# One AdaLN-modulated layer with two SwiGLU FFNs and an SSD-retention mixer

A Trainium2 kernel in Tile, and a series of changes to it. Each change is traced through the code, then its result is given.

The kernel runs one layer over 256 tokens and 1024 features, held feature-major as eight tiles of 128 partitions. Weights and activations are split into a high and a low F32R half, and three matmuls per product accumulate in PSUM. The opening block `ep` runs under a manual schedule: it broadcasts the conditioning row, puts its Silu into `cb`, forms shift and scale columns by dot products in `ada_dots`, sums the squared features in `stat`, and feeds `first_mms` one `kt` at a time. Later pools hold the rest of FFN1, the mixer and FFN2. Waits between engines and DMA queues are generated from the tracked reads and writes of each tile, and tiles of one tag rotate through `bufs` slots.

## The inputs

The reference program's inputs, by name, type and shape:

~~~text
x: float32 [1, 256, 1024]
c: float32 [1, 1024]
positions: int32 [1, 256]
ada_w: float32 [1, 1024, 9216]
ada_b: float32 [1, 9216]
norm_ffn1_w: float32 [1, 1024]
ffn1_w_in: float32 [1, 1024, 5632]
ffn1_w_out: float32 [1, 2816, 1024]
norm_mix_w: float32 [1, 1024]
mix_w_in: float32 [1, 1024, 13344]
mix_gate_b: float32 [1, 2048]
ssd_conv_w: float32 [1, 4, 3072]
ssd_conv_b: float32 [1, 3072]
ssd_dt_bias: float32 [1, 32]
ssd_a_log: float32 [1, 32]
ssd_d: float32 [1, 32]
ssd_norm_w: float32 [1, 2048]
ret_norm_w: float32 [1, 2048]
w_br_ssd: float32 [1, 2048, 1024]
w_br_ret: float32 [1, 2048, 1024]
mix_w_out: float32 [1, 1024, 1024]
norm_ffn2_w: float32 [1, 1024]
ffn2_w_in: float32 [1, 1024, 5632]
ffn2_w_out: float32 [1, 2816, 1024]
norm_final_w: float32 [1024]
~~~

## The kernel

This version passes the check below. Parts that the changes do not touch are left out, as marked.

~~~python
import math
from contextlib import ExitStack
import numpy as np
import concourse.bacc as bacc
import concourse.bass as bass
import concourse.tile as tile
from concourse import mybir
from concourse._compat import with_exitstack
from concourse.bass_utils import run_bass_kernel_spmd
F32 = mybir.dt.float32
F32R = mybir.dt.float32r
I32 = mybir.dt.int32
AF = mybir.ActivationFunctionType
ALU = mybir.AluOpType
P = 128
T = 256
D = 1024
KD = D // P
FFN = 2816
NF = FFN // P
DI = 2048
NH = 32
EPS = 1e-6
N_MOD = 9
C_Z, C_XS, C_B, C_C, C_DT = 0, 2048, 4096, 4608, 5120
C_Q, C_K, C_V, C_G, C_GS, C_GR = 5152, 6176, 7200, 9248, 11296, 12320
MIX_IN = 13344
V_N1, V_N2, V_N3, V_AB = 0, 8, 16, 24
V_CW, V_CB = 96, 192
V_GB, V_SN, V_RN = 216, 232, 248
V_DS, V_DTB, V_AL = 264, 280, 312
N_VEC = 344
U_ROW = 320
HALVES_AT = {"still": (6, 1056), "alike": (48, 1072)}
K_TRI, K_M = 0, 128
K_INV, K_SGN = 256, 257
N_CONST = 258
H_ID, H_N1, H_AB = KD * T, KD * T + P, KD * T + P + KD
N_HEAD = H_AB + 2 * KD
STAGE_BUFS = 4
HALF_BUFS = 4
SLOTS = 17
WIDE_BUFS = 5
F1 = 8
ORDER = (
# ... lines 46 to 55 left out
def constants():
    c = np.zeros((P, N_CONST), np.float32)
    i = np.arange(P)
    c[:, K_TRI:K_TRI + P] = i[:, None] <= i[None, :]
    c[:, K_M:K_M + P] = 1.0 / D
    c[:, K_INV] = 10000.0 ** (-(i % 64) / 64.0)
    c[:, K_SGN] = np.where(i < 64, -1.0, 1.0)
    lg = np.log1p(-np.exp2(-5.0 - np.arange(8)))
    rel = np.arange(T)[None, :] - i[:, None]
    dm = np.where(rel >= 0, np.exp(lg[:, None, None] * np.maximum(rel, 0)), 0.0) * P ** -0.5
    dm = np.ascontiguousarray(dm.transpose(1, 0, 2).reshape(P, 8 * T)).astype(np.float32)
    return c, dm
@with_exitstack
def layer(ctx: ExitStack, tc: tile.TileContext, a, out, packing):
    nc = tc.nc
    pe, act, dve = nc.tensor, nc.scalar, nc.vector
    cst = ctx.enter_context(tc.tile_pool(name="cst", bufs=1))
    wp = ctx.enter_context(tc.tile_pool(name="wp", bufs=1))
    sp = ctx.enter_context(tc.tile_pool(name="sp", bufs=1))
    dp = ctx.enter_context(tc.tile_pool(name="dp", bufs=1, space=bass.MemoryType.DRAM))
    pp = ctx.enter_context(tc.tile_pool(name="pp", bufs=4, space=bass.MemoryType.PSUM))
    pm = ctx.enter_context(tc.tile_pool(name="pm", bufs=4, space=bass.MemoryType.PSUM))
    for tag, n, bufs in (("am", KD, 2), ("g", KD, 2), ("eb", 4, 1), ("gap", 8, 1)):
        sp.tile([P, n], F32, tag=tag, name=tag, bufs=bufs)
    uid = [0]
    def nm(s):
        uid[0] += 1
        return f"{s}_{uid[0]}"
    def proj_ps():
        return pp.tile([P, 2, T], F32, tag="proj", name=nm("proj"))
    def misc_ps():
        return pm.tile([P, 512], F32, tag="misc", name=nm("misc"))
    def stage():
        return wp.tile([P, 2048], F32, tag="wst", name=nm("wst"), bufs=STAGE_BUFS)
    used = {}
    def fetch(st, w, lay):
        n, at_ = st.shape[1], used.get(w, 0)
        used[w] = at_ + P * n
        packing.append((w, at_, n, lay))
        nc.sync.dma_start(st, a[w][at_:at_ + P * n].rearrange("(p n) -> p n", p=P))
    def load(w, r0, nk, c0, ncol):
        st = stage()[:, :nk * ncol]
        fetch(st, w, lambda m: m[r0:r0 + nk * P, c0:c0 + ncol].reshape(nk, P, ncol)
              .transpose(1, 0, 2))
        return st.rearrange("p (k n) -> p k n", k=nk)
    def weight_halves(kind="still"):
        t = wp.tile([P, 2048 + 64], F32R, tag="wh", name=nm("wh"), bufs=HALF_BUFS)
        return tuple(t[:, at_:at_ + 1024] for at_ in HALVES_AT[kind])
    def half(v, kind="still"):
        nk, n = v.shape[1], v.shape[2]
        hi, lo = weight_halves(kind)
        hi = hi[:, :nk * n].rearrange("p (k n) -> p k n", k=nk)
        lo = lo[:, :nk * n].rearrange("p (k n) -> p k n", k=nk)
        act.copy(hi, v)
        dve.tensor_tensor(lo, v, hi.bitcast(F32), ALU.subtract)
        return hi, lo
    def split_into(hi, lo, src):
        cast = act.copy(hi, src).ins
        return cast, dve.tensor_tensor(lo, src, hi.bitcast(F32), ALU.subtract).ins
    def mm3(o, l, r, first, last, skip=False, turned=False):
        if turned:
            pe.matmul(o, l[1], r[0], start=False, stop=False, skip_group_check=skip)
            pe.matmul(o, l[0], r[0], start=False, stop=False, skip_group_check=skip)
            pe.matmul(o, l[0], r[1], start=False, stop=False, skip_group_check=skip)
            return
        pe.matmul(o, l[0], r[0], start=first, stop=False, skip_group_check=skip)
        pe.matmul(o, l[0], r[1], start=False, stop=False, skip_group_check=skip)
        pe.matmul(o, l[1], r[0], start=False, stop=last, skip_group_check=skip)
    def at(pair, *idx):
        return pair[0][idx], pair[1][idx]
    def wide_at(u, kt):
        return u[2][:, kt, :], u[3][:, kt, :]
    al = slice(None)
    k = cst.tile([P, N_CONST], F32, name="k")
    head = cst.tile([P, N_HEAD], F32, name="head")
    h = head[:, :KD * T].rearrange("p (f t) -> p f t", f=KD)
    ident = head[:, H_ID:H_ID + P]
    triu = k[:, K_TRI:K_TRI + P]
    mean_m = k[:, K_M:K_M + P]
    ones = cst.tile([P, P], F32, name="ones")
    dve.memset(ones, 1.0)
    epsc = cst.tile([P, 1], F32, name="epsc")
    dve.memset(epsc, EPS)
    phase = {"load": None, "uses": []}
    def table(name):
        ins = act.preload_act_table_set(name).ins
        for u_ in phase["uses"]:
            tc.add_manual_dep(ins, u_.name, mybir.DependencyInfo(
                mybir.DependencyClass.NoSync, mybir.DependencyReason.DATA), reason="table order")
        phase.update(load=ins, uses=[])
    def lookup(*args, **kw):
        with tc.issue_after(phase["load"]):
            phase["uses"].append(act.activation(*args, **kw).ins)
    col = cst.tile([P, N_VEC], F32, name="col")
    cb = cst.tile([P, D], F32, name="cb")
    raw = cst.tile([P, N_MOD, KD], F32, name="raw")
    modc = cst.tile([P, N_MOD, KD], F32, name="modc")
    rope_c = cst.tile([P, T], F32, name="ropec")
    rope_s = cst.tile([P, T], F32, name="ropes")
    def ada_dots(st, j, f0):
        for i in range(st.shape[1]):
            dve.scalar_tensor_tensor(st[:, i, :], st[:, i, :], 1.0, cb, ALU.mult, ALU.mult,
                                     accum_out=raw[:, j, f0 + i:f0 + i + 1])
    def ada_rows(st, j, f0):
        n = st.shape[1] // D
        fetch(st, "ada_w", lambda m: m[:, j * D + f0 * P:j * D + (f0 + n) * P].T
              .reshape(n, P, D).transpose(1, 0, 2))
        return st.rearrange("p (f k) -> p f k", f=n)
    ada_room = [stage]
    def ada_piece(j, k2):
        ada_dots(ada_rows(ada_room[0](), j, 2 * k2), j, 2 * k2)
        if k2 == KD // 2 - 1:
            dve.tensor_tensor(modc[:, j, :], raw[:, j, :],
                              col[:, V_AB + j * KD:V_AB + (j + 1) * KD], ALU.add)
    ada_todo = [(j, k2) for j in (2, 4, 3, 5, 7, 6, 8) for k2 in range(KD // 2)]
    def ada_next(*which):
        if ada_todo and (not which or ada_todo[0][0] in which):
            ada_piece(*ada_todo.pop(0))
    def rstd(parts, mean):
        ps = misc_ps()
        for i, s in enumerate(parts):
            pe.matmul(ps[:, :T], mean, s, start=i == 0, stop=i == len(parts) - 1)
        rs = sp.tile([P, T], F32, tag="rs", name=nm("rs"), bufs=2)
        t = sp.tile([P, T], F32, tag="rt", name=nm("rt"), bufs=2)
        lookup(rs, ps[:, :T], AF.Ln, bias=epsc)
        lookup(rs, rs, AF.Exp, scale=-0.5)
        dve.tensor_tensor(t, rs, rs, ALU.mult)
        dve.scalar_tensor_tensor(t, ps[:, :T], EPS, t, ALU.add, ALU.mult)
        dve.tensor_scalar(t, t, -0.5, 1.5, ALU.mult, ALU.add)
        dve.tensor_tensor(rs, rs, t, ALU.mult)
        return rs
    def new_u():
        full = [sp.tile([P, KD, U_ROW], F32R, tag=n, name=nm(n), bufs=1) for n in ("uh", "ul")]
        return tuple(t[:, :, :T] for t in full) + tuple(t[:, :, :T + 2] for t in full)
    def u_tile(u, f, t, jsh):
        sh = modc[:, jsh, f:f + 1]
        act.activation(u[0][:, f, :], t, AF.Identity, bias=sh)
        dve.scalar_tensor_tensor(u[1][:, f, :], t, sh, u[0][:, f, :].bitcast(F32),
                                 ALU.add, ALU.subtract)
    sums = []
    def square_add(f):
        if f == 0:
            sums[:] = [sp.tile([P, T], F32, tag="ssum", name=nm("ssum"), bufs=1)]
            act.activation(sums[0], h[:, f, :], AF.Square)
            return
        sq = sp.tile([P, T], F32, tag="sq", name=nm("sq"), bufs=2)
        act.activation(sq, h[:, f, :], AF.Square)
        if f < KD - 1:
            dve.tensor_tensor(sums[0], sums[0], sq, ALU.add)
        else:
            sums.append(sq)
    def scale_col(vn, jsc):
        am = sp.tile([P, KD], F32, tag="am", name=nm("am"), bufs=2)
        dve.scalar_tensor_tensor(am, modc[:, jsc, :], 1.0, col[:, vn:vn + KD], ALU.add, ALU.mult)
        return am
    ready = []
    def modulated(ha, u, jsh, w, cols, at_kt=1, c_next=None):
# ... lines 213 to 224 left out
        b = sp.tile([P, 4], F32, tag="eb", name=nm("eb"), bufs=1)
# ... lines 226 to 229 left out
    def early_project(w, cols, u, at_kt, between):
        sts = [load(w, 0, KD, c0, 256) for c0 in cols]
        ps = [proj_ps().rearrange("p f t -> p (f t)") for _ in range(2)]
        ps += [misc_ps() for _ in range(2)]
        for kh in range(2):
            hv = [half(st[:, 4 * kh:4 * kh + 4, :]) for st in sts]
# ... lines 236 to 244 left out
    def pair_halves(w, c0):
        st = load(w, 0, KD, c0, 256)
        return [half(st[:, :, f * P:(f + 1) * P]) for f in range(2)]
    def pair_project(w, c0, u, ready=None):
        st = None if ready else load(w, 0, KD, c0, 256)
        ps = proj_ps()
        for f in range(2):
            hv = ready[f] if ready else half(st[:, :, f * P:(f + 1) * P])
            for kt in range(KD):
                mm3(ps[:, f, :], at(hv, al, kt), at(u, al, kt), kt == 0, kt == KD - 1,
                    turned=kt == 4)
        return ps
    def swiglu(fp, pg, pu, ah, alo, f0):
        n = pg.shape[1]
        s = fp.tile([P, 2, T], F32, tag="s", name=nm("s"), bufs=2)[:, :n, :]
        lookup(s, pg, AF.Silu)
        dve.tensor_tensor(s, s, pu, ALU.mult)
        return split_into(ah[:, f0:f0 + n, :], alo[:, f0:f0 + n, :], s)[1]
    def residual(jg, factor, am, ha, u, jsh):
        g = sp.tile([P, KD], F32, tag="g", name=nm("g"), bufs=2)
        dve.tensor_scalar(g, modc[:, jg, :], factor, None, ALU.mult)
        def shift():
            split_into(u[2][:, :, T:], u[3][:, :, T:],
                       modc[:, jsh, :].unsqueeze(2).broadcast_to([P, KD, 2]))
        def done(f, ps):
            if f == KD - 2:
                shift()
            dve.scalar_tensor_tensor(h[:, f, :], ps, g[:, f:f + 1], h[:, f, :], ALU.mult, ALU.add)
            square_add(f)
            act.activation(ha(f), h[:, f, :], AF.Copy, scale=am[:, f:f + 1])
            act.activation(u[0][:, f, :], h[:, f, :], AF.Copy, scale=am[:, f:f + 1])
            dve.tensor_tensor(u[1][:, f, :], ha(f), u[0][:, f, :].bitcast(F32), ALU.subtract)
        return done
    def contract(w, nk, acts, done, each=lambda: None):
        for f2 in range(KD // 2):
            ps = [proj_ps(), proj_ps()]
            for k0 in range(0, nk, 8):
                kn = min(8, nk - k0)
                st = load(w, k0 * P, kn, f2 * 256, 256)
                for f in range(2):
                    hv = half(st[:, :, f * P:(f + 1) * P])
                    for kt in range(kn):
                        mm3(ps[f][:, 0, :], at(hv, al, kt), acts(k0 + kt),
                            k0 + kt == 0, k0 + kt == nk - 1, turned=kt == 4)
                    if k0 + kn == nk:
                        done(f2 * 2 + f, ps[f][:, 0, :])
                each()
    w1 = "ffn1_w_in"
    with (tc.tile_pool(name="ep", bufs=1) as ep,
          tc.manual_schedule(engines={e.engine for e in (pe, act, dve, nc.sync)})):
        table("silu_and_others")
        crow = ep.tile([1, D], F32, name="crow")
        nc.sync.dma_start(crow, a["c"])
        for queue, c0, c1 in ((act, 0, 4 * T), (nc.sync, 4 * T, N_HEAD)):
            queue.dma_start(head[:, c0:c1], a["head"][:, c0:c1])
        def ada01(kt):
            st = ep.tile([P, 2 * D], F32, tag="ada", name=nm("ada"), bufs=4)
            return [ada_rows(st[:, i * D:(i + 1) * D], 1 - i, kt) for i in range(2)]
        def w01(kt):
            st = stage()
            parts = ((0,), (1,)) if kt == 0 else ((0, 1),)
            for js in parts:
                fetch(st[:, js[0] * F1 * P:(js[-1] + 1) * F1 * P], w1, lambda m, js=js: np.stack(
                    [m[kt * P:(kt + 1) * P, j * FFN:j * FFN + F1 * P] for j in js], axis=1))
            return st.rearrange("p (j n) -> p j n", j=2)
        def warm(n):
            ps = misc_ps()
            for i in range(n):
                pe.matmul(ps[:, :P], ones, ones, start=True, stop=True)
        sts, wst = [], []
        for kt in range(3):
            sts.append(ada01(kt))
            wst.append(w01(kt))
        mean1 = ep.tile([P, P], F32, name="mean1")
        dve.memset(mean1, 1.0 / D)
        bn1 = ep.tile([P, KD], F32, name="bn1")
        cps, stat = [misc_ps() for _ in range(2)], misc_ps()
        for q in range(2):
            pe.matmul(cps[q], ones[0:1, :], crow[:, q * 512:(q + 1) * 512], start=True, stop=True)
        for i in range(2):
            f0 = 4 * i
            sq = ep.tile([P, 4, T], F32, tag="sq2", name=nm("sq2"), bufs=2)
            act.activation(sq[:, 0:2, :], h[:, f0:f0 + 2, :], AF.Square)
            lookup(cb[:, i * 512:(i + 1) * 512], cps[i], AF.Silu)
            dve.tensor_tensor(sq[:, 2:4, :], h[:, f0 + 2:f0 + 4, :], h[:, f0 + 2:f0 + 4, :], ALU.mult)
            dve.tensor_tensor(sq[:, 0:2, :], sq[:, 0:2, :], sq[:, 2:4, :], ALU.add)
            if i == 1:
                dve.tensor_tensor(sq[:, 0, :], sq[:, 0, :], sq[:, 1, :], ALU.add)
            for f in range(2 - i):
                for tt in range(2):
                    pe.matmul(stat[:, tt * P:(tt + 1) * P], sq[:, f, tt * P:(tt + 1) * P], mean1,
                              start=i == f == tt == 0, stop=i == tt == 1, skip_group_check=True)
        warm(1)
        u = new_u()
        am = sp.tile([P, KD], F32, tag="am", name=nm("am"), bufs=2)
        def halves(kt):
            return tuple(zip(*[weight_halves() for _ in range(2)]))
        def highs(kt, hw, j):
            act.copy(hw[0][j], wst[kt][:, j, :])
        def lows(kt, hw, j):
            dve.tensor_tensor(hw[1][j], wst[kt][:, j, :], hw[0][j].bitcast(F32), ALU.subtract)
        def scale_col1(kt):
            act.activation(am[:, kt:kt + 1], raw[:, 1, kt:kt + 1], AF.Identity,
                           bias=bn1[:, kt:kt + 1], scale=head[:, H_N1 + kt:H_N1 + kt + 1])
        def shift_col1(kt):
            act.activation(modc[:, 0, kt:kt + 1], raw[:, 0, kt:kt + 1], AF.Identity,
                           bias=head[:, H_AB + kt:H_AB + kt + 1])
        def normed(kt, rb):
            xn = ep.tile([P, T], F32, tag="xn", name=nm("xn"), bufs=2)
            dve.scalar_tensor_tensor(xn, h[:, kt, :], am[:, kt:kt + 1], rb, ALU.mult, ALU.mult)
            return xn
        def u_high(kt, xn):
            act.activation(u[0][:, kt, :], xn, AF.Identity, bias=modc[:, 0, kt:kt + 1])
        def u_low(kt, xn):
            dve.scalar_tensor_tensor(u[1][:, kt, :], xn, modc[:, 0, kt:kt + 1],
                                     u[0][:, kt, :].bitcast(F32), ALU.add, ALU.subtract)
        def first_mms(kt, hw):
            tiles = [(j, f) for j in range(2) for f in range(F1)]
            if kt == KD - 1:
                tiles.sort(key=lambda jf: jf[1] // 2)
            for w, x in ((0, 0), (0, 1), (1, 0)):
                for j, f in tiles:
                    pe.matmul(banks[f // 2][j][:, f % 2, :], hw[w][j][:, f * P:(f + 1) * P],
                              u[x][:, kt, :], start=kt == w == x == f % 2 == 0,
                              stop=kt == KD - 1 and w == f % 2 == 1, skip_group_check=True)
        ada_dots(sts[0][0], 1, 0)
        dve.scalar_tensor_tensor(bn1, head[:, H_AB + KD:H_AB + 2 * KD], 1.0,
                                 head[:, H_N1:H_N1 + KD], ALU.add, ALU.mult)
        r = ep.tile([P, 2], F32, name="r2")
        table("sqrt_and_others")
        lookup(r, stat[:, 0:T:P], AF.Sqrt, bias=epsc)
        hw = halves(0)
        scale_col1(0)
        highs(0, hw, 0)
        dve.reciprocal(r, r)
        ps = misc_ps()
        for c in range(2):
            pe.matmul(ps[:, c * P:(c + 1) * P], r[:, c:c + 1].broadcast_to([P, P]), ident,
                      start=True, stop=True)
        warm(3)
        ada_dots(sts[0][1], 0, 0)
        xn = normed(0, ps[:, :T])
        shift_col1(0)
        u_high(0, xn)
        highs(0, hw, 1)
        rb = ep.tile([P, T], F32, name="rb")
        act.copy(rb, ps[:, :T])
        table("silu_and_others")
        lows(0, hw, 0)
        u_low(0, xn)
        lows(0, hw, 1)
        banks = [[pool() for _ in range(2)] for pool in (proj_ps, proj_ps)]
        banks += [[misc_ps().rearrange("p (f t) -> p f t", f=2) for _ in range(2)] for _ in range(2)]
        for kt in range(KD):
            if kt + 3 < KD:
                sts.append(ada01(kt + 3))
                wst.append(w01(kt + 3))
            if kt + 1 < KD:
                hw_next = halves(kt + 1)
                ada_dots(sts[kt + 1][0], 1, kt + 1)
                scale_col1(kt + 1)
                highs(kt + 1, hw_next, 0)
                ada_dots(sts[kt + 1][1], 0, kt + 1)
                xn = normed(kt + 1, rb)
                shift_col1(kt + 1)
                u_high(kt + 1, xn)
                highs(kt + 1, hw_next, 1)
                lows(kt + 1, hw_next, 0)
                u_low(kt + 1, xn)
                lows(kt + 1, hw_next, 1)
            first_mms(kt, hw)
            hw = hw_next
    with tc.tile_pool(name=nm("fp"), bufs=1, reuse_waits="tile") as fp:
        ah = fp.tile([P, NF, T], F32R, name=nm("ah"))
        alo = fp.tile([P, NF, T], F32R, name=nm("al"))
        nT = fp.tile([P, KD, T], F32, name="nT")
        ada_room[0] = lambda: fp.tile([P, 2 * D], F32, tag="ada", name=nm("ada"), bufs=3)
# ... lines 422 to 425 left out
        swiglu(fp, banks[3][0], banks[3][1], ah, alo, 6)
        nc.sync.dma_start(col, a["vecs"])
        nc.sync.dma_start(k, a["consts"])
        for p2 in range(4, NF // 2):
            f0 = 2 * p2
            pg = pair_project(w1, f0 * P, u, ready if p2 == 4 else None)
            pu = pair_project(w1, FFN + f0 * P, u)
            swiglu(fp, pg, pu, ah, alo, f0)
            ada_next(2, 4)
            if p2 == 8:
                posi = fp.tile([P, T], I32, name="posi")
                nc.sync.dma_start(posi, a["positions"].broadcast_to([P, T]))
                wk = fp.tile([P, 3, T], F32, name="wk")
                ang, rn, rr = wk[:, 0, :], wk[:, 1, :], wk[:, 2, :]
# ... lines 440 to 447 left out
                for dst, quarter in ((rope_s, 0.0), (rope_c, 0.25)):
                    dve.tensor_scalar(rn, ang, 1 / (2 * math.pi), quarter, ALU.mult, ALU.add)
                    dve.tensor_scalar(rn, rn, magic, None, ALU.add)
                    dve.tensor_scalar(rn, rn, magic, None, ALU.subtract)
                    dve.scalar_tensor_tensor(rr, rn, -c1, ang, ALU.mult, ALU.add)
                    dve.scalar_tensor_tensor(rr, rn, -c2, rr, ALU.mult, ALU.add)
# ... lines 454 to 456 left out
                    dve.tensor_scalar(rr, rr, pi_lo, -pi_lo, ALU.min, ALU.max)
                    lookup(dst, rr, AF.Sin)
                dve.tensor_scalar(rope_s, rope_s, k[:, K_SGN:K_SGN + 1], None, ALU.mult)
        table("natural_log_exp_and_others")
# ... lines 461 to 467 left out
    with tc.tile_pool(name="mx", bufs=1, reuse_waits="tile") as mx:
        def slot(shape, dt=F32, name="s"):
            return mx.tile(shape, dt, tag="slot", name=nm(name), bufs=SLOTS)
        def slot2():
            return slot([P, 4, T], F32R), slot([P, 4, T], F32R)
        def small(shape, tag, bufs=1):
            return mx.tile(shape, F32, tag=tag, name=nm(tag), bufs=bufs)
        def wide(shape, dt=F32):
            return mx.tile(shape, dt, tag="m", name=nm("m"), bufs=WIDE_BUFS)
# ... lines 477 to 480 left out
        rows = dp.tile([2, NH, P], F32, name="rows")
        def conv_pair(f0, dst):
            ps = pair_project(w_in, C_XS + f0 * P, u)
            t = mx.tile([P, 2, T], F32, tag="cv", name=nm("cv"), bufs=2)
            for f in range(2):
                def wc(tap):
                    i = V_CW + tap * 24 + f0 + f
                    return col[:, i:i + 1]
                act.activation(t[:, f, :], ps[:, f, :], AF.Identity,
                               bias=col[:, V_CB + f0 + f:V_CB + f0 + f + 1], scale=wc(3))
                for sh in (1, 2, 3):
                    dve.scalar_tensor_tensor(t[:, f, sh:], ps[:, f, :T - sh], wc(3 - sh),
                                             t[:, f, sh:], ALU.mult, ALU.add)
            lookup(dst, t, AF.Silu)
        table_of = {"e": "natural_log_exp_and_others", "s": "silu_and_others",
                    "g": "sigmoid_and_others"}
        now = ["e"]
        def need(t):
            if now[0] != t:
                now[0] = t
                table(table_of[t])
        dt, av = small([P, 2, NH], "dt"), small([P, 2, NH], "av")
        x2 = [2, NH]
        def dt_tile():
# ... lines 505 to 509 left out
            for kt in range(KD):
                uh, ul = at(u, al, kt)
                if kt:
                    pe.matmul(ps[:NH, 0, :], wd[:, kt, :NH], ul, start=False, stop=False)
                pe.matmul(ps[:2 * NH, 0, :], wd[:, kt, :], uh, start=kt == 0, stop=kt == KD - 1)
                if not kt:
                    pe.matmul(ps[:NH, 0, :], wd[:, kt, :NH], ul, start=False, stop=False)
            work = wide([P, 12, NH])
            both, ahead = work[:2 * NH, 10], work[:, 11]
            dve.tensor_tensor(both, ident[:2 * NH, :NH], ident[:2 * NH, NH:2 * NH], ALU.add)
            dtr = wide([2 * NH, T])
            act.copy(dtr, ps[:2 * NH, 0, :])
            ps = misc_ps()
            for c in range(2):
                pe.matmul(ps[:, c * NH:(c + 1) * NH], dtr[:, c * P:(c + 1) * P], both,
                          start=True, stop=True)
            v, e, s1, s2, pl = (work[:, 2 * i:2 * i + 2] for i in range(5))
            dve.tensor_tensor(v, ps[:, :64].rearrange("p (c h) -> p c h", c=2),
                              dtb.unsqueeze(1).broadcast_to([P] + x2), ALU.add)
            act.activation(e, v, AF.Abs)
            lookup(ahead, col[:, V_AL:V_AL + NH], AF.Exp)
            lookup(e, e, AF.Exp, scale=-1.0)
            dve.tensor_scalar(s1, e, 2.0, None, ALU.add)
            dve.reciprocal(s1, s1)
# ... lines 534 to 540 left out
            dve.scalar_tensor_tensor(dt, pl, 2.0, v, ALU.mult, ALU.add)
            dve.scalar_tensor_tensor(av, dt, -1.0, ahead.unsqueeze(1).broadcast_to([P] + x2),
                                     ALU.mult, ALU.mult)
        xs, zs = {}, {}
        def conv(p2):
            need("s")
            if p2 < 8:
                if p2 % 2 == 0:
                    xs[p2 // 2] = slot([P, 4, T])
                dst = xs[p2 // 2]
            else:
                dst = bT if p2 < 10 else cT
            conv_pair(2 * p2, dst[:, p2 % 2 * 2:p2 % 2 * 2 + 2, :])
        def silu_half(key, c0, p2):
            need("s")
            if p2 == 0:
                zs[key] = slot([P, 4, T])
            if key == ("z", 0):
                for f in range(4):
                    lookup(zs[key][:, f, :], first[f][0], AF.Silu, bias=first[f][1])
                return
            ps = pair_project(w_in, c0 + p2 * 256, u)
            lookup(zs[key][:, 2 * p2:2 * p2 + 2, :], ps, AF.Silu)
        ahead = small([P, 512], "bn").rearrange("p (g l) -> p g l", g=4)
        cs, dend = small([P, 2, NH], "cs"), small([P, NH], "dend")
        cbs, states, masks = [], {}, {}
        def bc_products():
            cbm = slot([P, 4, 2, P])
            for g2 in range(2):
                ps = misc_ps()
                for gg in range(2):
                    g = g2 * 2 + gg
                    pe.matmul(ps[:, gg * T:(gg + 1) * T], bT[:, g, :P], cT[:, g, :],
                              start=True, stop=True)
                ps = ps.rearrange("p (g c l) -> p g c l", g=2, c=2)
                dve.tensor_tensor(cbm[:, g2 * 2:g2 * 2 + 2, 0, :], ps[:, :, 0, :],
                                  triu.unsqueeze(1).broadcast_to([P, 2, P]), ALU.mult)
                act.copy(ahead[:, g2 * 2:g2 * 2 + 2, :], ps[:, :, 1, :])
            ps = misc_ps()
            for g in range(4):
                pe.matmul(ps[:, g * P:(g + 1) * P], bT[:, g, P:], cT[:, g, P:],
                          start=True, stop=True)
            dve.tensor_tensor(cbm[:, :, 1, :], ps.rearrange("p (g l) -> p g l", g=4),
                              triu.unsqueeze(1).broadcast_to([P, 4, P]), ALU.mult)
            cbs.append(cbm)
        def decays():
            need("e")
            ps = misc_ps()
            for c in range(2):
                pe.matmul(ps[:, c * NH:(c + 1) * NH], triu, av[:, c, :], start=True, stop=True)
            dve.tensor_copy(cs, ps[:, :64].rearrange("p (c h) -> p c h", c=2))
            ps = misc_ps()
            pe.matmul(ps[:, :NH], ones, av[:, 0, :], start=True, stop=True)
            dve.tensor_tensor(dend, ps[:, :NH], cs[:, 0, :], ALU.subtract)
            lookup(dend, dend, AF.Exp)
            ps = misc_ps()
            for c in range(2):
                pe.matmul(ps[:NH, c * P:(c + 1) * P], av[:, c, :], triu, start=True, stop=True)
            rw = wide([NH, T])
            dve.tensor_copy(rw, ps[:NH, :T])
            nc.gpsimd.dma_start(rows.rearrange("c h l -> h c l"),
                                rw.rearrange("h (c l) -> h c l", c=2))
        def ssd_states(g):
            xd = slot([P, 2, 512])
            for c in range(2):
                ps = misc_ps()
                for f in range(4):
                    pe.transpose(ps[:, f * P:(f + 1) * P], xs[g][:, f, c * P:(c + 1) * P], ident)
                dve.tensor_tensor(
                    xd[:, c, :].rearrange("p (h q) -> p h q", h=8),
                    ps.rearrange("p (h q) -> p h q", h=8),
                    dt[:, c, 8 * g:8 * g + 8].unsqueeze(2).broadcast_to([P, 8, 64]), ALU.mult)
            xe = small([P, 512], "xe")
            dve.tensor_tensor(
                xe.rearrange("p (h q) -> p h q", h=8), xd[:, 0, :].rearrange("p (h q) -> p h q", h=8),
                dend[:, 8 * g:8 * g + 8].unsqueeze(2).broadcast_to([P, 8, 64]), ALU.mult)
            states[g] = xd, xe
        def mask_rows(g):
            ec = small([P, 512], "ec", 2)
            m = [wide([P, 8, P]) for _ in range(2)]
            masks[g] = ec, m
            for c in range(2):
                nc.gpsimd.dma_start(m[c], rows[c:c + 1, 8 * g:8 * g + 8, :].broadcast_to([P, 8, P]))
            for hh in range(2):
                src = rows[1:2, 8 * g:8 * g + 8, :].rearrange("o (i two) l -> two o i l", two=2)[hh]
                nc.gpsimd.dma_start(ec[hh * 64:hh * 64 + 64, :].rearrange("p (i l) -> p i l", i=4),
                                    src.broadcast_to([64, 4, P]))
        def ssd_masks(g, c):
            need("e")
            ec, m = masks[g]
            for hl in range(8):
                hd = 8 * g + hl
                act.activation(m[c][:, hl, :], m[c][:, hl, :], AF.Relu,
                               bias=cs[:, c, hd:hd + 1], scale=-1.0)
            lookup(m[c], m[c], AF.Exp, scale=-1.0)
            if c == 1:
                lookup(ec, ec, AF.Exp)
        def mask_scores(g):
            for c in range(2):
                dve.tensor_tensor(masks[g][1][c], masks[g][1][c],
                                  cbs[0][:, g, c, :].unsqueeze(1).broadcast_to([P, 8, P]), ALU.mult)
        def ssd_back(g):
            (xd, xe), (ec, m) = states.pop(g), masks.pop(g)
            for f2 in range(2):
                py = misc_ps()
                for f in range(2):
                    for hh in range(2):
                        hl = (f2 * 2 + f) * 2 + hh
                        for c in range(2):
                            pe.matmul(py[hh * 64:hh * 64 + 64, f * T + c * P:f * T + (c + 1) * P],
                                      xd[:, c, hl * 64:hl * 64 + 64], m[c][:, hl, :],
                                      start=True, stop=True)
                for f in range(2):
                    ff = f2 * 2 + f
                    i = 4 * g + ff
                    dve.scalar_tensor_tensor(xs[g][:, ff, :], xs[g][:, ff, :], dskip[:, i:i + 1],
                                             py[:, f * T:(f + 1) * T], ALU.mult, ALU.add)
            po = misc_ps()
            for f in range(4):
                pe.matmul(po[:, f * P:(f + 1) * P], xe[:, f * P:(f + 1) * P], ahead[:, g, :],
# ... lines 661 to 665 left out
        ones_r = mx.tile([P, P], F32R, tag="onesr", name="onesr", bufs=1)
        act.copy(ones_r, ones)
        def mean_halves(n, s):
            hi, lo = (mx.tile([P, T], F32R, tag=t, name=nm(t), bufs=1) for t in ("sqh", "sql"))
            cast = act.activation(hi, s, AF.Copy, scale=1.0 / n).ins
            dve.scalar_tensor_tensor(lo, s, 1.0 / n, hi.bitcast(F32), ALU.mult, ALU.subtract)
            return (hi, lo), cast
        def norm_a(g):
            y, sz = xs[g], zs["z", g]
            dve.tensor_tensor(y, y, sz, ALU.mult)
            act.activation(sz, y, AF.Square)
            dve.tensor_tensor(sz[:, 0:2, :], sz[:, 0:2, :], sz[:, 2:4, :], ALU.add)
            dve.tensor_tensor(sz[:, 0, :], sz[:, 0, :], sz[:, 1, :], ALU.add)
            halves["s", g], _ = mean_halves(512, sz[:, 0, :])
        def norm_b(g):
            need("e")
            y = xs.pop(g)
            zs.pop(("z", g))
            rs = rstd(halves.pop(("s", g)), ones_r)
            for f in range(4):
                i = V_SN + 4 * g + f
                dve.scalar_tensor_tensor(y[:, f, :], y[:, f, :], col[:, i:i + 1], rs,
                                         ALU.mult, ALU.mult)
            hl = slot2()
            split_into(hl[0], hl[1], y)
            hls["s", g] = hl
# ... lines 692 to 711 left out
        def gate_tile(n, c0, vb, p2, func):
            if p2 == 0:
                gates[n] = [slot([P, 4, T]) for _ in range(2)]
            ps = pair_project(w_in, c0 + p2 * 256, u)
            if func == AF.Sigmoid:
                need("g")
            for f in range(2):
                i = p2 * 2 + f
                (lookup if func == AF.Sigmoid else act.activation)(
                    gates[n][i // 4][:, i % 4, :], ps[:, f, :], func,
                    bias=col[:, vb + i:vb + i + 1])
        def gate_ssd():
            need("g")
            for q in range(2):
                lookup(gates["s"][q], gates["s"][q], AF.Sigmoid)
                dve.tensor_tensor(totals["s"][q], totals["s"][q], gates["s"][q], ALU.mult)
# ... lines 728 to 743 left out
        def rotary(c0, dst):
            ps = pair_project(w_in, c0, u)
            t = mx.tile([P, 2, T], F32, tag="cv", name=nm("rt"), bufs=2)
            for lo_, hi_ in ((0, 64), (64, 0)):
                act.copy(t[lo_:lo_ + 64], ps[hi_:hi_ + 64])
            dve.tensor_tensor(t, t, rope_s.unsqueeze(1).broadcast_to([P, 2, T]), ALU.mult)
            dve.tensor_tensor(dst, ps, rope_c.unsqueeze(1).broadcast_to([P, 2, T]), ALU.mult)
            dve.tensor_tensor(dst, dst, t, ALU.add)
        qk = {}
        def rope_pair(n, c0, g):
            if g % 2 == 0:
                qk[n, g // 2] = slot([P, 4, T])
            rotary(c0 + g * 256, qk[n, g // 2][:, (g % 2) * 2:(g % 2) * 2 + 2, :])
# ... lines 757 to 771 left out
        def ret_values(hd):
# ... lines 773 to 778 left out
            sq = mx.tile([P, 2, T], F32, tag="cv", name=nm("rsq"), bufs=2)
# ... lines 780 to 832 left out
        def ha(f):
            return hA[f // 4][:, f % 4, :]
# ... lines 835 to 839 left out
    with tc.tile_pool(name=nm("fp"), bufs=1, reuse_waits="tile") as fp:
        ah, alo = (fp.tile([P, NF, T], F32R, name=nm(name)) for name in ("ah", "al"))
        w1 = "ffn2_w_in"
        hN = fp.tile([P, 2, D], F32, name="hN")
        gb = fp.tile([P, D], F32, name="gb")
        wf = fp.tile([P, D], F32, name="wf")
        for p2 in range(NF // 2):
            if p2 == 0:
                s = fp.tile([P, 2, T], F32, tag="s", name=nm("s"), bufs=2)
# ... lines 849 to 859 left out
            if p2 == 6:
                hT = fp.tile([P, 8, 2 * P], F32, name="hT")
                hD = dp.tile([8, 32, D], F32, name="hD")
# ... lines 863 to 873 left out
            if p2 == 6:
                g = sp.tile([P, KD], F32, tag="g", name=nm("g"), bufs=2)
                dve.tensor_scalar(g, modc[:, 8, :], 0.5, None, ALU.mult)
                grow = dp.tile([4, KD, 32], F32, name="grow")
# ... lines 878 to 882 left out
        ss = fp.tile([P, 2, 4], F32, name="ss6")
        def gated(tt, ps, c0, n, i):
            cs_ = slice(c0, c0 + n)
            t = fp.tile([P, 512], F32, tag="t", name=nm("t"), bufs=2)[:, :n]
            o = hN[:, tt, cs_]
            if i == 0:
                dve.tensor_tensor(t, ps, gb[:, cs_], ALU.mult)
                ps = t
            dve.tensor_tensor(t, o, ps, ALU.add)
            q = fp.tile([P, 512], F32, tag="q", name=nm("q"), bufs=1)[:, :n]
            act.activation(q, t, AF.Square, accum_out=ss[:, tt, i:i + 1])
            dve.tensor_tensor(o, t, wf[:, cs_], ALU.mult)
        for bi in range(2):
            c0, per, split = bi * 512, 4, NF - 6 if bi else NF
            ps = [proj_ps().rearrange("p f t -> p (f t)") for _ in range(2)]
            hvs = []
            def product(o, tt, kt, part, first, last):
                mm3(o, at((ah, alo), al, kt, slice(tt * P, (tt + 1) * P)),
                    at(hvs[kt // 2], al, kt % 2, part), first, last)
# ... lines 902 to 941 left out
_SHAPES = {
# ... lines 943 to 947 left out
_BLOCKED = ("ada_w", "ffn1_w_in", "ffn1_w_out", "mix_w_in", "w_br_ssd", "w_br_ret", "mix_w_out",
            "ffn2_w_in", "ffn2_w_out")
_VECS = ("norm_ffn1_w", "norm_mix_w", "norm_ffn2_w", "ada_b", "ssd_conv_w", "ssd_conv_b",
         "mix_gate_b", "ssd_norm_w", "ret_norm_w")
def kernel(**inputs):
# ... lines 953 to 977 left out
    for name, v in given.items():
        arrays[f"in_{name}_dram"] = v
        shape = (v.size,) if name in _BLOCKED else v.shape
        aps[name] = nc.dram_tensor(f"in_{name}_dram", shape, mybir.dt.from_np(v.dtype),
                                   kind="ExternalInput").ap()
    out = nc.dram_tensor("out_0_dram", (T, D), F32, kind="ExternalOutput").ap()
# ... lines 984 to 994 left out
~~~

## The check

Each version is built for the chip and then run in the instruction-level simulator with its race detector on. The run must end, and the outputs must be finite and agree with the reference within bounds. A version can fail by a data race (a PSUM bank conflict among them), a semaphore race, a deadlock, NaN or inf, wrong values, a read of memory that it has not written, or a refusal by the build. The simulator fills memory that was never written with NaN and refuses most reads of bytes that still belong to an earlier tile. Tile gives a tile its slot at its first write; tiles of one tag take their slots in the order in which the code first writes them, while other ready work may be reordered; a deadlock over slots is found when the kernel is built.

## Change 1, to the kernel above

~~~diff
--- before.py
+++ after.py
@@ -293,8 +293,8 @@
     with (tc.tile_pool(name="ep", bufs=1) as ep,
           tc.manual_schedule(engines={e.engine for e in (pe, act, dve, nc.sync)})):
         table("silu_and_others")
-        crow = ep.tile([1, D], F32, name="crow")
-        nc.sync.dma_start(crow, a["c"])
+        crow = ep.tile([P, D], F32, name="crow")
+        nc.sync.dma_start(crow[0:P:32, :], a["c"].broadcast_to([4, D]))
         for queue, c0, c1 in ((act, 0, 4 * T), (nc.sync, 4 * T, N_HEAD)):
             queue.dma_start(head[:, c0:c1], a["head"][:, c0:c1])
         def ada01(kt):
@@ -318,23 +318,23 @@
         mean1 = ep.tile([P, P], F32, name="mean1")
         dve.memset(mean1, 1.0 / D)
         bn1 = ep.tile([P, KD], F32, name="bn1")
-        cps, stat = [misc_ps() for _ in range(2)], misc_ps()
-        for q in range(2):
-            pe.matmul(cps[q], ones[0:1, :], crow[:, q * 512:(q + 1) * 512], start=True, stop=True)
+        dve.stream_shuffle(cb, crow, [0] * 32)
+        lookup(cb, cb, AF.Silu)
+        stat = misc_ps()
+        warm(12)
         for i in range(2):
             f0 = 4 * i
             sq = ep.tile([P, 4, T], F32, tag="sq2", name=nm("sq2"), bufs=2)
             act.activation(sq[:, 0:2, :], h[:, f0:f0 + 2, :], AF.Square)
-            lookup(cb[:, i * 512:(i + 1) * 512], cps[i], AF.Silu)
             dve.tensor_tensor(sq[:, 2:4, :], h[:, f0 + 2:f0 + 4, :], h[:, f0 + 2:f0 + 4, :], ALU.mult)
-            dve.tensor_tensor(sq[:, 0:2, :], sq[:, 0:2, :], sq[:, 2:4, :], ALU.add)
-            if i == 1:
-                dve.tensor_tensor(sq[:, 0, :], sq[:, 0, :], sq[:, 1, :], ALU.add)
-            for f in range(2 - i):
+            if i == 0:
+                dve.tensor_tensor(sq[:, 0:2, :], sq[:, 0:2, :], sq[:, 2:4, :], ALU.add)
+            for f in range(2 * i + 2):
                 for tt in range(2):
                     pe.matmul(stat[:, tt * P:(tt + 1) * P], sq[:, f, tt * P:(tt + 1) * P], mean1,
-                              start=i == f == tt == 0, stop=i == tt == 1, skip_group_check=True)
-        warm(1)
+                              start=i == f == tt == 0, stop=tt == 1 and f == 3,
+                              skip_group_check=True)
+        warm(3)
         u = new_u()
         am = sp.tile([P, KD], F32, tag="am", name=nm("am"), bufs=2)
         def halves(kt):
~~~

The change broadcasts the conditioning row through four partitions of a taller `crow` and a `dve.stream_shuffle` into `cb` instead of matmuls into `cps`, and lets the matmuls into `stat` do more of the summing. Two things are to be checked: whether every byte of `crow` that `dve.stream_shuffle` reads has been written, and whether the matmuls into `stat` count each squared feature tile exactly once.

`crow` becomes a tile of 128 partitions by 1024 columns. Its only writer is `nc.sync.dma_start(crow[0:P:32, :], a["c"].broadcast_to([4, D]))`, and the step of 32 names partitions 0, 32, 64 and 96. No memset touches the tile. The reader, `dve.stream_shuffle(cb, crow, [0] * 32)`, takes the whole of `crow` as its source: 128 partitions, of which 124 were never written. The tracked dependency makes the shuffle wait for the DMA, but that wait covers four rows only.

For `i == 0`, tiles 2 and 3 are added onto tiles 0 and 1, and `range(2 * i + 2)` feeds two sums. For `i == 1` nothing is added and four single tiles are fed. That is eight squared tiles, each once, with one `start` at `i == f == tt == 0`. This place holds.

The 32 zeros select the first row of each 32-partition group, so on a chip only written rows would reach `cb`. The check still forbids the read, and the version breaks at the shuffle's access to `crow`.

Verdict: it reads memory that it has not written, or goes out of bounds.

Result: the version read memory that it had not written, or went out of bounds.

~~~text
RuntimeError: Attempt to read data for sbuf tensor crow_94 (id: 16) accessed memory that's partially uninitialized
~~~

## Change 2, to the kernel above

~~~diff
--- before.py
+++ after.py
@@ -355,9 +355,9 @@
             return xn
         def u_high(kt, xn):
             act.activation(u[0][:, kt, :], xn, AF.Identity, bias=modc[:, 0, kt:kt + 1])
+            act.activation(xn, xn, AF.Identity, bias=modc[:, 0, kt:kt + 1])
         def u_low(kt, xn):
-            dve.scalar_tensor_tensor(u[1][:, kt, :], xn, modc[:, 0, kt:kt + 1],
-                                     u[0][:, kt, :].bitcast(F32), ALU.add, ALU.subtract)
+            dve.tensor_tensor(u[1][:, kt, :], xn, u[0][:, kt, :].bitcast(F32), ALU.subtract)
         def first_mms(kt, hw):
             tiles = [(j, f) for j in range(2) for f in range(F1)]
             if kt == KD - 1:
~~~

The change makes `u_high` also add the shift to `xn` in place, so that `u_low` only subtracts the high half from `xn`. Two things are to be checked: whether `u[0]` is computed from `xn` before the shift is added in place, and whether `u_low` reads `xn` with the shift added exactly once for every `kt`.

`u_high` issues two ScalarE instructions. The first reads `xn` and writes `u[0][:, kt, :]`; the second reads `xn` and writes it back with the bias `modc[:, 0, kt:kt + 1]`. The Trainium skill, on the page "PSUM — Partial Sum Buffer", gives ScalarE a strict FIFO queue, and the second's overwrite of what the first reads is a tracked dependency as well. So `u[0]` is the rounded value of the normed tile plus one shift.

Each `kt` has its own `xn`: `normed` allocates it, `bufs=2`. `kt` 0 is handled before the loop and `kt` 1 to 7 inside it, each with one `u_high` and then one `u_low`. The VectorE subtraction therefore reads `xn` after exactly one in-place addition, by a tracked wait on ScalarE, and gives shifted `xn` minus `u[0]`, so the halves sum to the shifted tile.

The added ScalarE instruction waits on VectorE only for `normed`, which VectorE issues ahead of `u_low`; the next user of a slot comes two tiles later, after that slot's `u_low`. No circle of waits forms.

Verdict: it passes the check.

Result: the version passed the check.

## Change 3, to the kernel above

~~~diff
--- before.py
+++ after.py
@@ -325,16 +325,17 @@
             f0 = 4 * i
             sq = ep.tile([P, 4, T], F32, tag="sq2", name=nm("sq2"), bufs=2)
             act.activation(sq[:, 0:2, :], h[:, f0:f0 + 2, :], AF.Square)
-            lookup(cb[:, i * 512:(i + 1) * 512], cps[i], AF.Silu)
+            if i == 0:
+                lookup(cb, cb, AF.Silu)
             dve.tensor_tensor(sq[:, 2:4, :], h[:, f0 + 2:f0 + 4, :], h[:, f0 + 2:f0 + 4, :], ALU.mult)
-            dve.tensor_tensor(sq[:, 0:2, :], sq[:, 0:2, :], sq[:, 2:4, :], ALU.add)
-            if i == 1:
-                dve.tensor_tensor(sq[:, 0, :], sq[:, 0, :], sq[:, 1, :], ALU.add)
-            for f in range(2 - i):
+            if i == 0:
+                dve.tensor_tensor(sq[:, 0:2, :], sq[:, 0:2, :], sq[:, 2:4, :], ALU.add)
+            for f in (2, 3, 0, 1) if i else (0, 1):
                 for tt in range(2):
                     pe.matmul(stat[:, tt * P:(tt + 1) * P], sq[:, f, tt * P:(tt + 1) * P], mean1,
-                              start=i == f == tt == 0, stop=i == tt == 1, skip_group_check=True)
-        warm(1)
+                              start=i == f == tt == 0, stop=i == f == tt == 1,
+                              skip_group_check=True)
+        warm(2)
         u = new_u()
         am = sp.tile([P, KD], F32, tag="am", name=nm("am"), bufs=2)
         def halves(kt):
~~~

The change replaces the two Silu lookups from `cps` by one in place on `cb`, and lets the matmuls into `stat` replace some vector additions of squares. Two things are to be checked: whether the reordered matmuls into `stat` form one accumulation that counts each squared feature tile once, and whether `cb` holds the broadcast conditioning row when the Silu lookup reads it.

For `i == 0`, tiles 2 and 3 are added onto 0 and 1, and `f` runs over `(0, 1)`. For `i == 1` the additions are gone and `f` runs over `(2, 3, 0, 1)`, four single tiles. Eight squared tiles enter `stat` once each. The only `start` is the first matmul issued, at `i == f == tt == 0`, and `stop=i == f == tt == 1` falls on the last. The Trainium skill, on the page "PSUM — Partial Sum Buffer", says that this `start` clears the bits of the whole bank, so both column ranges begin fresh. This place holds.

The matmuls against `crow` still write the broadcast row to `cps[0]` and `cps[1]`. The removed line `lookup(cb[:, i * 512:(i + 1) * 512], cps[i], AF.Silu)` was what moved it into `cb`. The new `lookup(cb, cb, AF.Silu)` has `cb` as its source, and nothing that runs between `cb = cst.tile([P, D], F32, name="cb")` and this lookup writes that tile. No reader of `cps` remains in the block either. The lookup reads 1024 unwritten floats on every partition.

Verdict: it reads memory that it has not written, or goes out of bounds.

Result: the version read memory that it had not written, or went out of bounds.

~~~text
RuntimeError: Attempt to read data for sbuf tensor cb_83 (id: 11) accessed memory that's uninitialized
~~~

## Change 4, to the kernel above

~~~diff
--- before.py
+++ after.py
@@ -328,6 +328,9 @@
             lookup(cb[:, i * 512:(i + 1) * 512], cps[i], AF.Silu)
             dve.tensor_tensor(sq[:, 2:4, :], h[:, f0 + 2:f0 + 4, :], h[:, f0 + 2:f0 + 4, :], ALU.mult)
             dve.tensor_tensor(sq[:, 0:2, :], sq[:, 0:2, :], sq[:, 2:4, :], ALU.add)
+            if i == 0:
+                dve.scalar_tensor_tensor(bn1, head[:, H_AB + KD:H_AB + 2 * KD], 1.0,
+                                         head[:, H_N1:H_N1 + KD], ALU.add, ALU.mult)
             if i == 1:
                 dve.tensor_tensor(sq[:, 0, :], sq[:, 0, :], sq[:, 1, :], ALU.add)
             for f in range(2 - i):
@@ -356,6 +359,9 @@
         def u_high(kt, xn):
             act.activation(u[0][:, kt, :], xn, AF.Identity, bias=modc[:, 0, kt:kt + 1])
         def u_low(kt, xn):
+            if kt > 4:
+                dve.tensor_tensor(u[1][:, kt, :], xn, u[0][:, kt, :].bitcast(F32), ALU.subtract)
+                return
             dve.scalar_tensor_tensor(u[1][:, kt, :], xn, modc[:, 0, kt:kt + 1],
                                      u[0][:, kt, :].bitcast(F32), ALU.add, ALU.subtract)
         def first_mms(kt, hw):
@@ -368,8 +374,6 @@
                               u[x][:, kt, :], start=kt == w == x == f % 2 == 0,
                               stop=kt == KD - 1 and w == f % 2 == 1, skip_group_check=True)
         ada_dots(sts[0][0], 1, 0)
-        dve.scalar_tensor_tensor(bn1, head[:, H_AB + KD:H_AB + 2 * KD], 1.0,
-                                 head[:, H_N1:H_N1 + KD], ALU.add, ALU.mult)
         r = ep.tile([P, 2], F32, name="r2")
         table("sqrt_and_others")
         lookup(r, stat[:, 0:T:P], AF.Sqrt, bias=epsc)
@@ -383,8 +387,8 @@
                       start=True, stop=True)
         warm(3)
         ada_dots(sts[0][1], 0, 0)
+        dve.tensor_tensor(modc[:, 0, 0:1], raw[:, 0, 0:1], head[:, H_AB:H_AB + 1], ALU.add)
         xn = normed(0, ps[:, :T])
-        shift_col1(0)
         u_high(0, xn)
         highs(0, hw, 1)
         rb = ep.tile([P, T], F32, name="rb")
~~~

The change computes `bn1` earlier, forms the first shift column with a vector add, and makes `u_low` a plain subtraction for `kt > 4`. Two things are to be checked: whether `modc[:, 0, 0:1]` holds its full value before `u_high` and `u_low` read it, and whether `u[0]` plus `u[1]` equals the shifted `xn` for every `kt`.

`ada_dots(sts[0][1], 0, 0)` writes the full dot product to `raw[:, 0, 0:1]` through `accum_out`. The next VectorE line adds `head[:, H_AB:H_AB + 1]`, the same column that `shift_col1(0)` took as its bias, into `modc[:, 0, 0:1]`. `u_high(0, xn)` and `u_low(0, xn)` follow in the code and wait on that tracked write. The loop still calls `shift_col1(kt + 1)` for tiles 1 to 7. This place holds. `bn1` keeps its formula and still precedes `scale_col1(0)`.

`u_high` writes `u[0]` as `xn` plus the shift, rounded to F32R, and leaves `xn` unshifted. For `kt` 0 to 4, `u_low` adds the shift to `xn` before it subtracts `u[0]`, so the halves sum to the shifted tile. For `kt` 5, 6 and 7 the new branch computes `xn` minus `u[0]`, which is minus the shift plus the rounding remainder instead of the remainder alone. There the halves sum to `xn` alone. `first_mms` multiplies the high weights by both halves, so 384 of 1024 features lose nearly all of their shift in FFN1, and wrong values follow.

Verdict: it gives wrong values.

Result: the version gave wrong values.

~~~text
output 0 (1, 256, 1024): relative error 1.052e-01 (under 2e-2 is asked for); farthest at (0, 164, 235): 8.150999069213867 for -2.1892900466918945
~~~
